# A change to a kernel

A Trainium2 kernel in raw Bass. Each change is traced through the code before it is run; then its result is given, and at the end why.

## The inputs

From the reference program:

~~~python
D_MODEL = 1024
BATCH = 1
SEQ = 256
DEPTH = 1
GRID_W = 64
CTX_LEN = 256
N_MIXERS = 2
CONV_WIDTH = 3
GLA_HEADS = 4
GLA_DK_TOT = D_MODEL // 2
GLA_DV_TOT = D_MODEL
GLA_DK = GLA_DK_TOT // GLA_HEADS
GLA_DV = GLA_DV_TOT // GLA_HEADS
GLA_GATE_RANK = 16
GLA_TAU = 16.0
GLA_CHUNK = 64
D_FF = -(-8 * D_MODEL // (3 * 256)) * 256
N_ADA = 6
EPS = 1e-6
DEPTH_2 = 2
D_FF_2 = 2816
N_NORMS = 6
HEAD_DIM = 64
CONV_CH = 512
CONV_K = 31
SWA_HQ = 8
SWA_HKV = 2
SWA_G = SWA_HQ // SWA_HKV
WINDOW = 128
BLK = 128
FOX_H = 16
AB_IN = 2 * CONV_CH + SWA_HQ * HEAD_DIM + 2 * SWA_HKV * HEAD_DIM
AB_OUT = CONV_CH + SWA_HQ * HEAD_DIM
FOX_IN = 3 * FOX_H * HEAD_DIM + FOX_H
FOX_OUT = FOX_H * HEAD_DIM
NEG = -1e30
_drawn_inputs = setup_inputs
def setup_inputs(seed=0):
    out = dict(first_inputs(seed))
    for name, value in second_inputs(seed + 1).items():
        if name != "x":
            out[name + "_2"] = value
    return out
def setup_inputs(seed=0):
    import zlib
    import numpy as np
    out = dict(_drawn_inputs(seed))
    spreads = {}
    factors = {'norm1_g': 3.016, 'norm2_g': 6.493, 'conv_ln_b_2': 2.976}
    for name, (base, spread) in spreads.items():
        noise = np.random.default_rng([zlib.crc32(name.encode()), seed]).standard_normal(out[name].shape)
        drawn = base * np.exp(spread * noise) if base else spread * noise
        out[name] = __import__('jax').numpy.asarray(drawn.astype(out[name].dtype))
    for name, factor in factors.items():
        out[name] = (out[name] * factor).astype(out[name].dtype)
    return out
~~~

## The kernel

This version passes the check below. Parts that the changes do not touch are left out, as marked.

~~~python
from contextlib import ExitStack
import concourse.bass as bass
from concourse import mybir
ALU = mybir.AluOpType
ACT = mybir.ActivationFunctionType
F32 = mybir.dt.float32
F32R = mybir.dt.float32r
AX_X = mybir.AxisListType.X
P = 128
SEQ = 256
TOKT = SEQ // P
D = 1024
KT = D // P
# ... lines 14 to 17 left out
FF = 2816
FCH = 256
NCH = FF // FCH
FFN_UNITS = 3 * NCH
# ... lines 22 to 30 left out
FOX_H = 16
GRID_W = 64
CONV, FFN0, FFN1, AB, FFN2, FFN3, FOX, FFN4 = range(8)
# ... lines 34 to 54 left out
NORMED = (CONV, FFN0)
# ... lines 56 to 80 left out
def block_program(nc, out, **w):
# ... lines 82 to 103 left out
    with ExitStack() as ctx:
        def sb(name, shape, dt=F32):
            return ctx.enter_context(nc.sbuf_tensor(name, shape, dt))
        def sem(name):
            return ctx.enter_context(nc.semaphore(name))
        ps = ctx.enter_context(nc.psum_tensor("ps", [P, 8, 512], F32))
# ... lines 110 to 114 left out
        xn = sb("xn", [P, TOKT, D])
        xT_pair = sb("xT_pair", [P, 2, KT, SEQ], F32R)
        xT_hi, xT_lo = xT_pair[:, 0, :, :], xT_pair[:, 1, :, :]
        yT_hi = sb("yT_hi", [P, KT, SEQ], F32R)
        yT_lo = sb("yT_lo", [P, KT, SEQ], F32R)
        act_pair = sb("act_pair", [P, 2 * TOKT, FCH])
        sil = act_pair[:, 0:TOKT, :]
        hid = act_pair[:, TOKT:2 * TOKT, :]
        hT_hi = sb("hT_hi", [P, 2, SEQ], F32R)
        hT_lo = sb("hT_lo", [P, 2, SEQ], F32R)
        rows = sb("rows", [P, 4, D])
        ident = sb("ident", [P, P])
# ... lines 127 to 209 left out
        x_landed = [sem(f"x_landed{i}") for i in range(TOKT)]
# ... lines 211 to 241 left out
        ada_row_a = sem("ada_row_a")
# ... lines 243 to 245 left out
        y_tok0 = sem("y_tok0")
# ... lines 247 to 256 left out
        x_mid = sem("x_mid")
        gained = sem("gained")
# ... lines 259 to 265 left out
        xT_hi_ok = sem("xT_hi_ok")
        xT_ok = sem("xT_ok")
        rows_landed = sem("rows_landed")
        out_landed = sem("out_landed")
        up_tok0 = sem("up_tok0")
        sil_done = sem("sil_done")
        hid_done = sem("hid_done")
# ... lines 273 to 278 stand in the diff
        gate_ok = sem("gate_ok")
        sil_wide = sem("sil_wide")
        up_rest_ok = sem("up_rest_ok")
        up_sum = sem("up_sum")
        hid_wide = sem("hid_wide")
        r_ps = sem("r_ps")
# ... lines 285 to 353 left out
        WIDE_BANK = (2, 3, 0, 1)
# ... lines 355 to 367 left out
        def _(sp):
# ... lines 369 to 384 left out
            def load_rows(s):
# ... lines 386 to 390 left out
                sp.dma_start(rows[:, 1, :], post).then_inc(rows_landed, 16)
                if s + 1 in NORMED:
                    sp.dma_start(rows[:, 0, :], norm_row(*PRE_ROW[s + 1])).then_inc(rows_landed, 16)
# ... lines 394 to 456 left out
            sp.dma_start(rows[:, 0, :], w["norm2_g"].to_broadcast([P, D])).then_inc(g2_row_landed, 16)
# ... lines 458 to 511 left out
            for t in range(TOKT):
# ... lines 513 to 516 left out
            sp.wait_ge(out_landed, 16 * 2 * TOKT)
        @block.tensor
        def _(pe):
            def product(o, a_hi, a_lo, b_hi, b_lo, first, last):
                pe.matmul(o, a_hi, b_lo, start=first, stop=False, skip_group_check=True)
                pe.matmul(o, a_hi, b_hi, start=False, stop=False, skip_group_check=True)
                return pe.matmul(o, a_lo, b_hi, start=False, stop=last, skip_group_check=True)
# ... lines 524 to 526 left out
            def tok(t):
                return slice(t * P, (t + 1) * P)
            def turn_x(s, t):
                if s in NORMED:
                    pe.wait_ge(xn_done, xn_count(s, t))
                for h in range(2):
                    if s == FFN1:
                        pe.wait_ge(x_mid, 2 * t + h + 1)
# ... lines 535 to 538 left out
                    for k in range(4):
                        tr = pe.transpose(ps[:, turn_bank(s, t, h), tok(k)], (xn if s in NORMED else x)[:, t, tok(4 * h + k)], ident[:, :])
                    tr.then_inc(xT_ps, 1)
            def keep_warm(count, bank=3):
                for _ in range(count):
                    pe.matmul(ps[:, bank, 0:P], ones[:, :], ones[:, :], start=True, stop=True)
            def fresh_hi(s, n, h, t, bank):
                hi, lo = unit(n)
                pe.wait_ge(xT_hi_ok, 4 * s + 2 * t + h + 1)
                for k in range(4):
                    c = slice(k * 512, (k + 1) * 512)
                    x_k = xT_hi[:, 4 * h + k, tok(t)]
                    pe.matmul(ps[:, bank, :], x_k, lo[:, c], start=h == 0 and k == 0, stop=False, skip_group_check=True)
                    pe.matmul(ps[:, bank, :], x_k, hi[:, c], start=False, stop=False, skip_group_check=True)
            def fresh_lo(s, n, h, t, bank):
                hi, _ = unit(n)
                pe.wait_ge(xT_ok, 4 * s + 2 * t + h + 1)
                for k in range(4):
                    mm = pe.matmul(ps[:, bank, :], xT_lo[:, 4 * h + k, tok(t)], hi[:, k * 512:(k + 1) * 512], start=False,
                                   stop=h == 1 and k == 3, skip_group_check=True)
                return mm
            def first_units(s, banks):
# ... lines 561 to 563 left out
                fresh_hi(s, n, 0, 0, banks[0])
                fresh_lo(s, n, 0, 0, banks[0])
                fresh_hi(s, n + 1, 1, 0, banks[0])
                turn_x(s, 1)
                mm = fresh_lo(s, n + 1, 1, 0, banks[0])
                if s in FFNS:
                    mm.then_inc(up_tok0, 1)
                fresh_hi(s, n, 0, 1, banks[1])
                fresh_lo(s, n, 0, 1, banks[1]).then_inc(w_used, 1)
            def second_unit(s, bank):
                fresh_hi(s, BASE[s] + 1, 1, 1, bank)
                fresh_lo(s, BASE[s] + 1, 1, 1, bank).then_inc(w_used, 1)
            def up_part(n, k0, t, j=0):
                hi, lo = unit(n, j)
                for k in range(4):
                    c = slice(k * 512, (k + 1) * 512)
# ... lines 580 to 589 stand in the diff
                for t in range(TOKT):
                    c = 2 * x_event(s) + t
                    tr = pe.transpose(ps[:, 5, tok(t)], stat[:, 2, c:c + 1].to_broadcast([P, P]), ident[:, :])
                tr.then_inc(r_ps, 1)
            def wide_part(n, u, blocks, j=0):
                hi, lo = unit(n, j)
                for b in blocks:
                    bank = WIDE_BANK[b]
                    cols = [slice(k * 512 + b * P, k * 512 + (b + 1) * P) for k in range(4)]
                    for k in range(4):
                        pe.matmul(ps[:, bank, 0:SEQ], lo[:, cols[k]], xT_hi[:, 4 * u + k, :], start=u == 0 and k == 0, stop=False,
                                  skip_group_check=True)
                    for k in range(4):
                        mm = pe.matmul(ps[:, bank, :].rearrange("p (s c) -> p s c", s=2), hi[:, cols[k]], xT_pair[:, :, 4 * u + k, :],
                                       start=False, stop=u == 1 and k == 3, skip_group_check=True)
                return mm
            def down_part(n, aT_hi, aT_lo, k0, t, first, last, j=0, ks=(0, 1), quick=False):
                hi, lo = unit(n, j)
                for k in ks:
                    for h in range(2):
                        c = slice(k * D + h * 512, k * D + (h + 1) * 512)
                        mm = product(ps[:, 4 + 2 * t + h, :], aT_hi[:, k0 + k, tok(t)], aT_lo[:, k0 + k, tok(t)],
                                     hi[:, c], lo[:, c], first and k == 0, last and k == 1)
                        if quick and k == 1 and h == 0:
                            mm.then_inc(y_first, 1)
                return mm
            def ffn(s):
# ... lines 617 to 622 left out
                def wide_end(j):
                    wide_part(n, 1, (0, 1), j).then_inc(gate_ps, 1)
                    wide_part(n, 1, (2, 3), j).then_inc(w_used, 1)
                    pe.wait_ge(hT_ok, NCH * f + j)
                    down_part(n + 1, hT_hi, hT_lo, 0, 0, isinstance(j, int), False, j)
                    down_part(n + 1, hT_hi, hT_lo, 0, 1, isinstance(j, int), False, j).then_inc(w_used, 1)
# ... lines 629 to 635 stand in the diff
                with pe.Fori(2, NCH - 1) as i:
                    pe.wait_ge(gate_sum, v - 1 + i)
                    wide_part(n - 1, 0, (0, 1), i)
                    pe.wait_ge(up_sum, v - 1 + i)
                    wide_part(n - 1, 0, (2, 3), i).then_inc(w_used, 1)
                    wide_end(i)
                last = n + FFN_UNITS - 1
                pe.wait_ge(gate_sum, v + WIDE)
                pe.wait_ge(up_sum, v + WIDE)
                if s == FFN0:
                    pe.wait_ge(ada_p_done, ADA_CH)
                    gate_row(0)
                up_part(last - 3, 0, 0)
                up_part(last - 3, 0, 1).then_inc(w_used, 1)
                up_part(last - 2, 4, 0).then_inc(up_tok0, 1)
                up_part(last - 2, 4, 1).then_inc(w_used, 1)
                if s == FFN0:
                    pe.wait_ge(ada_row_a, 3)
                    gate_row(1)
# ... lines 655 to 664 stand in the diff
                    turn_x(s + 1, 0)
                down_part(last, yT_hi, yT_lo, 0, 1, False, True, ks=(1,), quick=(s, 1) in QUICK).then_inc(w_used, 1)
            def channel_ks(i, bank, u, hi, lo, k):
                for c in range(4):
                    w_k = [v[:, k * 512 + c * P:k * 512 + (c + 1) * P] for v in (hi, lo)]
                    mm = product(ps[:, bank + c // 2, (c % 2) * SEQ:(c % 2 + 1) * SEQ], *w_k,
# ... lines 671 to 674 left out
            def channel_unit(i, bank, u):
                hi, lo = unit(BASE[CONV] + i)
                for k in range(4):
                    channel_ks(i, bank, u, hi, lo, k)
# ... lines 679 to 687 left out
            def column_sums(bank, pieces, k0):
                for j in range(2):
                    for h in range(2):
                        g = 2 * j + h
                        mm = pe.matmul(ps[32 * g:32 * g + 32, bank, :], cond32[:, k0 + j, :],
# ... lines 693 to 716 left out
            def token_part(n, second, bank, t):
                hi, lo = unit(n)
                for k in range(4):
                    c = slice(k * 512, (k + 1) * 512)
                    kt = 4 * second + k
                    mm = product(ps[:, bank, :], xT_hi[:, kt, tok(t)], xT_lo[:, kt, tok(t)], hi[:, c], lo[:, c],
                                 kt == 0, kt == KT - 1)
                return mm
            def pair_part(n, h, bank):
                hi, lo = unit(n)
                for k in range(4 * h, 4 * h + 4):
                    for c in range(2):
                        w_k = [v[:, k * 256 + c * P:k * 256 + (c + 1) * P] for v in (hi, lo)]
                        mm = product(ps[:, bank, c * SEQ:(c + 1) * SEQ], *w_k, xT_hi[:, k, :], xT_lo[:, k, :],
# ... lines 731 to 753 left out
            def turn_probs(s, i):
                pe.wait_ge(p_done, first_item[s] + i + 1)
                for g in range(2):
                    for b in range(3):
                        tr = pe.transpose(ps[:, item_bank(i) + g, tok(b)], p_of[s][:, i % 2, g, tok(b)], ident[:, :])
                tr.then_inc(pT_psd, 1)
# ... lines 760 to 771 left out
            pe.transpose(ps[:, 5, 0:KT], cond_rows[:, :], ident[0:KT, 0:KT]).then_inc(c_ps, 1)
            keep_warm(18, bank=7)
            pe.wait_ge(cond32_ok, 1)
            for t in range(TOKT):
                pe.wait_ge(xn_done, t + 1)
                for k in range(KT):
                    tr = pe.transpose(ps[:, k // 2, (k % 2) * SEQ + t * P:(k % 2) * SEQ + (t + 1) * P], xn[:, t, tok(k)], ident[:, :])
                    if t == 1 and k % 2:
                        tr.then_inc(xT_ps, 1)
# ... lines 781 to 786 left out
            pe.transpose(ps[:, 7, 0:P], par_rows[:, 1, :], ident[:, :]).then_inc(par_ps, 1)
# ... lines 788 to 831 left out
            for i, tk in ((0, 0), (0, 1), (1, 0), (1, 1), (2, 0), (3, 0), (2, 1), (3, 1)):
# ... lines 833 to 836 left out
                elif i == 3:
                    mm.then_inc(y_tok0, 1)
# ... lines 839 to 850 left out
            def turn_mix_r(s, bank):
                pe.wait_ge(x_rstd, 2 * x_event(s) + 2)
                for t in range(TOKT):
                    tr = pe.transpose(ps[:, bank, tok(t)], token_factor(s, t).to_broadcast([P, P]), ident[:, :])
                tr.then_inc(mix_r_ps, 1)
# ... lines 856 to 859 left out
            def turn_glu(t):
                pe.wait_ge(evac_v, 5 + t)
                for c in range(CCT):
                    tr = pe.transpose(ps[:, t, tok(c)], sig[:, t, tok(c)], ident[:, :])
                tr.then_inc(glu_ps, 1)
# ... lines 865 to 878 left out
            for t in range(TOKT):
                tr = pe.transpose(ps[:, 3, SEQ + t * P:SEQ + (t + 1) * P], v_chan[:, tok(t)], ident[:, :])
            tr.then_inc(vT_ps, 1)
# ... lines 882 to 912 left out
            for t in range(TOKT):
                for c in range(CCT):
                    tr = pe.transpose(ps[:, 6 + t, tok(c)], acc31[:, c, tok(t)], ident[:, :])
                tr.then_inc(ln_ps, 1)
# ... lines 917 to 924 left out
            for t in range(TOKT):
                for c in range(CCT):
                    tr = pe.transpose(ps[:, 6 + c // 2, (c % 2) * SEQ + t * P:(c % 2) * SEQ + (t + 1) * P],
                                      ln_y[:, t, tok(c)], ident[:, :])
                tr.then_inc(lnT_ps, 1)
# ... lines 930 to 932 left out
            down_part(n + 7, yT_hi, yT_lo, 4, 1, True, False).then_inc(w_used, 1)
            down_part(n + 8, yT_hi, yT_lo, 6, 1, False, False).then_inc(w_used, 1)
            pe.wait_ge(yT_ok, 3)
            down_part(n + 9, yT_hi, yT_lo, 0, 0, False, False)
            down_part(n + 10, yT_hi, yT_lo, 2, 0, False, True).then_inc(y_tok0, 1)
            down_part(n + 9, yT_hi, yT_lo, 0, 1, False, False).then_inc(w_used, 1)
            down_part(n + 10, yT_hi, yT_lo, 2, 1, False, True, ks=(0,))
            turn_x(FFN2, 0)
            down_part(n + 10, yT_hi, yT_lo, 2, 1, False, True, ks=(1,)).then_inc(w_used, 1)
# ... lines 942 to 979 left out
            for t in range(TOKT):
                tr = pe.transpose(ps[:, 0, SEQ + t * FOX_H:SEQ + (t + 1) * FOX_H], cT[0:FOX_H, tok(t)], ident[0:FOX_H, 0:FOX_H])
            tr.then_inc(zf_p, 1)
# ... lines 983 to 994 left out
            def out_part(u, t, ks=(0, 1)):
                pe.wait_ge(oT_ok, 4 + 2 * (u - 12) + ks[-1] + 1)
# ... lines 997 to 1001 left out
                elif u == 15:
                    mm.then_inc(y_tok0, 1)
# ... lines 1004 to 1030 left out
        def _(act):
# ... lines 1032 to 1036 left out
            def split(n, j=0, wait_used=True):
# ... lines 1038 to 1044 left out
                if g is None:
                    act.activation(w_hi[:, slot_of(n), :], raw[:, slot_of(n), :], ACT.Copy).then_inc(hi_ready, 1)
# ... lines 1047 to 1063 left out
            def root_y(b, t):
# ... lines 1065 to 1067 left out
                act.wait_ge(w_used if t else y_tok0, weight_count(y_unit(b)) if t else b + 1)
# ... lines 1069 to 1073 left out
            def quick_root(b, t):
# ... lines 1075 to 1080 left out
                act.wait_ge(w_used if t else y_tok0, weight_count(y_unit(b)) if t else b + 1)
# ... lines 1082 to 1104 left out
            def between(b, func=None):
# ... lines 1106 to 1112 left out
                def summed_square(t):
                    c = 2 * FINAL_EVENT + t
                    act.wait_ge(x_mid, 2 * t + 2)
                    act.activation(tmp[:, t, :], x[:, t, :], ACT.Square, scale=D ** -0.5,
                                   accum_out=stat[:, 0, c:c + 1]).then_inc(x_sq, 1)
                def gained_square(t):
                    c = 2 * x_event(s) + t
                    act.wait_ge(gained, t + 1)
# ... lines 1121 to 1124 left out
                if b == CONV:
                    act.wait_ge(ada_row_a, 2)
# ... lines 1127 to 1164 left out
            def ffn(s):
                f, n = ffn_index(s), BASE[s]
                v = weight_count(n)
                def gates(j):
                    for t in range(TOKT):
# ... lines 1170 to 1176 left out
                def turned(j, bank, dst):
                    act.wait_ge(hT_ps, 2 * f + (2 if j else 1))
                    act.activation(dst, ps[:, bank, :].rearrange("p (f c) -> p f c", f=2), ACT.Copy).then_inc(hT_hi_ok, 1)
                def wide(j):
                    split(n + 2, j)
                    act.wait_ge(gate_ps, WIDE * f + j)
                    act.activation(gate_rest, ps[:, 2:4, SEQ:2 * SEQ], ACT.Copy).then_inc(gate_rest_ok, 1)
# ... lines 1184 to 1189 left out
                    act.activation(up_rest, ps[:, 0:2, SEQ:2 * SEQ], ACT.Copy).then_inc(up_rest_ok, 1)
# ... lines 1191 to 1193 left out
                    act.activation(hT_hi[:, :, :], hid, ACT.Copy).then_inc(hT_hi_ok, 1)
# ... lines 1195 to 1197 left out
                if s == FFN0:
# ... lines 1199 to 1202 left out
                if s in FOLDED:
                    act.wait_ge(r_ps, f)
                    act.activation(r_cols, ps[:, 5, 0:SEQ], ACT.Copy).then_inc(r_ok, 1)
                turned(0, 4, hT_hi[:, :, :])
                with act.Fori(1, NCH - 1) as j:
                    wide(j)
                def gate_row(h):
                    act.wait_ge(ada_ps, 4 + h)
                    act.activation(rows[:, 2, h * 512:(h + 1) * 512], ps[:, 3, :], ACT.Copy).then_inc(ada_row_a, 1)
                if s == FFN0:
                    gate_row(0)
                split(n + FFN_UNITS - 1)
                gates(NCH - 1)
# ... lines 1216 to 1222 stand in the diff
            act.dma_start(par_rows[C_B1:C_B1 + 16, 0, :], w["ada_b"][:, 0:2 * D].rearrange("l (r q) -> (l r) q", q=P)).then_inc(par_landed, 16)
            act.wait_ge(consts, 1)
            warm_up(ACT.Silu)
            act.wait_ge(c_ps, 1)
            act.activation(cond[:, :], ps[:, 5, 0:KT], ACT.Silu).then_inc(cond_ready, 1)
            warm_up(ACT.Sqrt)
# ... lines 1229 to 1238 left out
            for t in range(TOKT):
# ... lines 1240 to 1242 left out
            act.activation(xnT[:, 0:2, :].rearrange("p k c -> p (k c)"), ps[:, 0, :], ACT.Copy).then_inc(xnT_first, 1)
            n = BASE[CONV]
            def half_out(q):
                act.wait_ge(half_ps, q + 1)
                act.activation(half_sum, ps[:, 0 if q else 4, :], ACT.Copy).then_inc(half_sb, 1)
            def split_part(i, a):
# ... lines 1249 to 1252 left out
                act.activation(w_hi[:, slot_of(i), c], raw[:, slot_of(i), c], ACT.Copy).then_inc(hi_ready if a else part_hi, 1)
# ... lines 1254 to 1260 left out
            act.activation(par[:, :], ps[:, 6, 0:N_PAR], ACT.Copy).then_inc(par_ready, 1)
# ... lines 1262 to 1280 left out
            def gate_out(h):
# ... lines 1282 to 1284 left out
                act.activation(gate_c[:, :, :].rearrange("p a b -> p (a b)"),
                               ps[:, 6:8, :].rearrange("p b n -> p (b n)"), ACT.Copy).then_inc(evac_a, 1)
# ... lines 1287 to 1292 left out
            def conv_hi(h):
                act.wait_ge(evac_v, 2 * h + 2)
                act.activation(yT_hi[:, 4 * h:4 * h + 4, :], conv_y[:, :, :], ACT.Copy).then_inc(yT_hi_ok, 1)
# ... lines 1296 to 1313 left out
            act.activation(rows[:, 1, :], ps[:, 0:2, :].rearrange("p b n -> p (b n)"), ACT.Copy).then_inc(ada_row_a, 1)
            act.wait_ge(ada_ps, 3)
            act.activation(mod[:, 0, :], ps[:, 2, 0:KT], ACT.Copy).then_inc(ada_row_a, 1)
# ... lines 1317 to 1328 left out
            def probs_out(s, i):
                act.wait_ge(pT_psd, first_item[s] + i + 1)
                act.activation(pT_of[s][:, i % 2, 0, :], ps[:, item_bank(i), 0:384], ACT.Copy).then_inc(pT_okA, 1)
            def outputs_hi(s, i):
                act.wait_ge(o_ps, first_item[s] + i + 1)
                act.activation(yT_hi[:, out_kt[s] + i, :], ps[:, item_bank(i), 0:SEQ], ACT.Copy).then_inc(oT_hi_ok, 1)
# ... lines 1335 to 1340 left out
            def glu_out(t):
                act.wait_ge(glu_ps, t + 1)
                act.activation(glu_y[:, :, t * P:(t + 1) * P],
                               ps[:, t, :].rearrange("p (c n) -> p c n", c=CCT), ACT.Copy).then_inc(evac_a, 1)
# ... lines 1345 to 1348 left out
            def queries_out(u):
                act.wait_ge(w_used, weight_count(n + u))
                i = 2 * (u - 5)
                act.activation(q_ab[:, i:i + 2, :], ps[:, u - 1, :].rearrange("p (a c) -> p a c", a=2),
                               ACT.Copy).then_inc(evac_a, 1)
# ... lines 1354 to 1361 left out
            act.activation(mix_r, ps[:, 3, 0:SEQ], ACT.Copy).then_inc(mix_r_ok, 1)
# ... lines 1363 to 1368 left out
            act.activation(v_chan, ps[:, 3, 0:SEQ], ACT.Copy).then_inc(v_chan_ok, 1)
# ... lines 1370 to 1408 left out
            act.activation(yT_hi[:, 0:4, :], ab_y, ACT.Copy).then_inc(yT_hi_ok, 1)
# ... lines 1410 to 1419 left out
            act.activation(mix_r, ps[:, 1, 0:SEQ], ACT.Copy).then_inc(mix_r_ok, 1)
# ... lines 1421 to 1440 left out
            def fox_queries_out(u):
                act.wait_ge(w_used, weight_count(n + u))
                i = 2 * ((u - 4) // 2)
                act.activation(q_fox[:, i:i + 2, :],
                               ps[:, 4 + u % 4, :].rearrange("p (a c) -> p a c", a=2), ACT.Copy).then_inc(evac_a, 1)
# ... lines 1446 to 1450 left out
            act.activation(zf[:, 6, :], ps[:, 0, SEQ:SEQ + 2 * FOX_H], ACT.Copy, scale=-1.0).then_inc(zf_a, 1)
# ... lines 1452 to 1477 left out
        def _(dve):
# ... lines 1479 to 1483 left out
            def split(n, j=0):
# ... lines 1485 to 1488 left out
                if g is None:
                    dve.tensor_tensor(w_lo[:, slot_of(n), :], raw[:, slot_of(n), :], w_hi[:, slot_of(n), :].bitcast(F32),
                                      ALU.subtract).then_inc(raw_done, 1)
# ... lines 1492 to 1523 left out
            def quick_residual(b, t):
# ... lines 1525 to 1529 left out
                for h in range(2):
                    if h:
                        dve.wait_ge(y_sq, e + 1)
                    dve.scalar_tensor_tensor(tmp[:, t, h * HALF:(h + 1) * HALF], ps[:, 4 + 2 * t + h, :], 1.0 if b == FOX else 0.5,
                                             rows[:, 1, h * HALF:(h + 1) * HALF], ALU.mult, ALU.mult).then_inc(y_gained, 1)
# ... lines 1535 to 1537 left out
                for h in range(2):
                    dve.wait_ge(y_gained, 2 * q + h + 1)
                    dve.scalar_tensor_tensor(x[:, t, h * HALF:(h + 1) * HALF], tmp[:, t, h * HALF:(h + 1) * HALF], stat[:, 2, c:c + 1],
                                             x[:, t, h * HALF:(h + 1) * HALF], ALU.mult, ALU.add).then_inc(x_new, 1)
            def residual(b, t):
# ... lines 1543 to 1545 left out
                if b == FFN0:
                    dve.wait_ge(ada_row_a, 4)
                if b <= FFN0:
                    dve.wait_ge(w_used if t else y_tok0, weight_count(y_unit(b)) if t else b + 1)
                    dve.tensor_tensor(tmp[:, t, :], output(t), rows[:, 2 if b else 1, :], ALU.mult).then_inc(t_done, 1)
                    scale = 1.0
                else:
                    e = 2 * (b - FFN1) + t
                    r = reciprocal_root(STAT_Y + e, y_std, y_rstd, e + 1)
                    dve.scalar_tensor_tensor(tmp[:, t, :], output(t), r, rows[:, 1, :], ALU.mult, ALU.mult).then_inc(t_done, 1)
                    scale = 1.0 if b in (AB, FOX) else 0.5
                dve.wait_ge(t_done, 2 * b + t + 1 - sum(q < (b, t) for q in QUICK))
                for h in range(2):
                    c = slice(h * 512, (h + 1) * 512)
                    o = dve.scalar_tensor_tensor(x[:, t, c], tmp[:, t, c], scale, x[:, t, c], ALU.mult, ALU.add)
                    o.then_inc(x_mid if b == FFN0 else x_new, 1)
            def joined_roots():
# ... lines 1563 to 1565 left out
                link(dve.tensor_scalar(stat[:, 1, c:c + 2], stat[:, 0, f:f + 2], EPS, EPS * EPS, ALU.mult, ALU.add))
# ... lines 1567 to 1571 left out
            def final_x(t):
                f = 2 * FINAL_EVENT + t
                for h in range(2):
                    c = slice(h * 512, (h + 1) * 512)
                    dve.tensor_scalar(x[:, t, c], xn[:, t, c], stat[:, 2, f:f + 1], None, ALU.mult).then_inc(x_new, 1)
            def norm_x(s, t):
                r = rms_x(x_event(s), t)
                dve.scalar_tensor_tensor(xn[:, t, :], x[:, t, :], r, rows[:, 0, :], ALU.mult, ALU.mult).then_inc(xn_done, 1)
            def turned_lo(s, t):
                for h in range(2):
                    at = xT_lo[:, 4 * h:4 * h + 4, t * P:(t + 1) * P]
                    dve.wait_ge(xT_hi_ok, 4 * s + 2 * t + h + 1)
                    if s == FFN0:
                        for k in range(4 * h, 4 * h + 4):
                            o = dve.scalar_tensor_tensor(xT_lo[:, k, t * P:(t + 1) * P], ps[:, turn_bank(s, t, h), (k % 4) * P:(k % 4 + 1) * P],
                                                         mod[:, 0, k:k + 1], xT_hi[:, k, t * P:(t + 1) * P].bitcast(F32),
                                                         ALU.add, ALU.subtract)
                        o.then_inc(xT_ok, 1)
                        continue
                    if s in MIXERS:
                        g = C_MIX + 8 * MIXERS.index(s) + 4 * h
                        for k in range(4):
                            o = dve.scalar_tensor_tensor(xT_lo[:, 4 * h + k, t * P:(t + 1) * P], ps[:, turn_bank(s, t, h), k * P:(k + 1) * P],
                                                         par[:, g + k:g + k + 1], xT_hi[:, 4 * h + k, t * P:(t + 1) * P].bitcast(F32),
                                                         ALU.mult, ALU.subtract)
                        o.then_inc(xT_ok, 1)
                        continue
                    dve.tensor_tensor(at, ps[:, turn_bank(s, t, h), :].rearrange("p (k c) -> p k c", k=4),
                                      xT_hi[:, 4 * h:4 * h + 4, t * P:(t + 1) * P].bitcast(F32), ALU.subtract).then_inc(xT_ok, 1)
            def between(b):
# ... lines 1602 to 1606 left out
                if b == CONV:
                    norm_x(s, 0)
                    residual(b, 1)
                    turned_lo(s, 0)
                    split_piece(n, (0, 1, 2, 3))
                    norm_x(s, 1)
# ... lines 1613 to 1618 stand in the diff
                    turned_lo(s, 1)
                    split(n + 1)
                    joined_roots()
                elif s in UNSCALED:
                    split_piece(n, (0, 1))
                    turned_lo(s, 0)
# ... lines 1625 to 1631 left out
                if s < 8 and b != FFN0:
                    split(n + 1)
            def gate_weights():
# ... lines 1635 to 1637 left out
                dve.tensor_tensor(zf_lo.rearrange("p k (o h) -> p k o h", o=8), zf_8,
                                  zf_hi.bitcast(F32).rearrange("p k (o h) -> p k o h", o=8), ALU.subtract).then_inc(zf_ok, 1)
            def ffn(s):
                f, n = ffn_index(s), BASE[s]
                def hidden(j):
                    for t in range(TOKT):
                        dve.wait_ge(sil_done, 4 * f + t + (3 if j else 1))
                        dve.tensor_tensor(hid[:, t, :], ps[:, t, FCH:2 * FCH], sil[:, t, :], ALU.mult).then_inc(hid_done, 1)
                def turned(j, bank, dst, hi):
                    dve.wait_ge(hT_hi_ok, NCH * f + 1 + j)
                    dve.tensor_tensor(dst, ps[:, bank, :].rearrange("p (f c) -> p f c", f=2), hi.bitcast(F32),
                                      ALU.subtract).then_inc(hT_ok, 1)
                def wide(j):
                    dve.wait_ge(gate_rest_ok, WIDE * f + j)
                    dve.tensor_tensor(gate_s, ps[:, 2:4, 0:SEQ], gate_rest, ALU.add).then_inc(gate_sum, 1)
                    if s in FOLDED:
                        dve.wait_ge(gate_sum, WIDE * f + j)
                        dve.tensor_tensor(gate_s, gate_s, r_cols.rearrange("p (o c) -> p o c", o=1).to_broadcast([P, 2, SEQ]),
                                          ALU.mult).then_inc(gate_ok, 1)
                    split(n + 2, j)
                    dve.wait_ge(hT_ok, NCH * f + j)
                    dve.wait_ge(up_rest_ok, WIDE * f + j)
                    dve.tensor_tensor(hid, ps[:, 0:2, 0:SEQ], up_rest, ALU.add).then_inc(up_sum, 1)
                    dve.wait_ge(up_sum, WIDE * f + j)
                    dve.wait_ge(sil_wide, WIDE * f + j)
                    dve.tensor_tensor(hid, hid, sil, ALU.mult).then_inc(hid_wide, 1)
                    split(n + 3, j)
                    dve.wait_ge(hT_hi_ok, NCH * f + 1 + j)
                    dve.tensor_tensor(hT_lo[:, :, :], hid, hT_hi[:, :, :].bitcast(F32), ALU.subtract).then_inc(hT_ok, 1)
                    split(n + 4, j)
                if s in FOLDED:
                    c = 2 * x_event(s)
                    dve.scalar_tensor_tensor(stat[:, 0, EPS_Y:EPS_Y + 2], stat[:, 1, c:c + 2], EPS, stat[:, 1, c:c + 2],
                                             ALU.mult, ALU.mult).then_inc(eps_y_ok, 1)
# ... lines 1672 to 1674 left out
                turned(0, 4, hT_lo[:, :, :], hT_hi[:, :, :])
                if s == FFN1:
                    for t in range(TOKT):
                        final_x(t)
                if s == FFN2:
                    gate_weights()
                if s in FOLDED:
                    dve.wait_ge(r_ok, f)
                with dve.Fori(1, NCH - 1) as j:
                    wide(j)
# ... lines 1685 to 1691 stand in the diff
                dve.tensor_scalar(xn[:, t, :], x[:, t, :], rms_x(0, t), None, ALU.mult).then_inc(xn_done, 1)
            def modulation(q):
                dve.wait_ge(mod_ps, q + 1)
                c = slice(2 * q, 2 * q + 2)
                sums = ps[:, 1 if q else 5, 0:4].rearrange("p (s c) -> p s c", s=2)
                dve.tensor_tensor(mod[:, :, c], sums, par[:, C_B1:C_B1 + 16].rearrange("p (s c) -> p s c", s=2)[:, :, c],
                                  ALU.add).then_inc(mod_mid, 1)
                dve.wait_ge(mod_mid, q + 1)
                dve.scalar_tensor_tensor(mod[:, 1, c], mod[:, 1, c], 1.0, par[:, C_G1 + 2 * q:C_G1 + 2 * q + 2],
                                         ALU.add, ALU.mult).then_inc(mod_ok, 1)
                dve.wait_ge(mod_ok, q + 1)
            def modulated_lo(b):
                fresh = soft[:, :, :].rearrange("p a b -> p (a b)").rearrange("p (k c) -> p k c", k=2)
                for i, k in enumerate((2 * b, 2 * b + 1)):
                    o = dve.tensor_scalar(fresh[:, i, :], xnT[:, k, :], mod[:, 1, k:k + 1], mod[:, 0, k:k + 1], ALU.mult, ALU.add)
# ... lines 1707 to 1711 left out
                dve.tensor_tensor(xT_lo[:, 2 * b:2 * b + 2, :], fresh, xT_hi[:, 2 * b:2 * b + 2, :].bitcast(F32),
                                  ALU.subtract).then_inc(xT_ok, 1)
            def split_part(i, a, ks=(0, 1)):
# ... lines 1715 to 1718 left out
                for k in ks:
                    c = slice((2 * a + k) * 512, (2 * a + k + 1) * 512)
                    dve.tensor_tensor(w_lo[:, slot_of(i), c], raw[:, slot_of(i), c], w_hi[:, slot_of(i), c].bitcast(F32),
                                      ALU.subtract).then_inc(raw_done if 2 * a + k == 3 else part_lo, 1)
# ... lines 1723 to 1748 left out
            def u_out(h):
                dve.wait_ge(w_used, weight_count(n + (9 if h else 4)))
                dve.wait_ge(evac_a, h + 1)
                for b in range(2):
                    u = dve.tensor_tensor(u_pad[:, 2 * b:2 * b + 2, :, 1:GRID_W + 1],
                                          ps[:, 2 + b, :].rearrange("p (a r c) -> p a r c", a=2, r=4),
                                          gate_c[:, 2 * b:2 * b + 2, :].rearrange("p a (r c) -> p a r c", r=4), ALU.mult)
                u.then_inc(evac_v, 1)
            def outer_taps(h):
                for i, tp in ((0, 0), (1, 2)):
                    for c in range(CCT):
# ... lines 1760 to 1765 left out
                        dve.scalar_tensor_tensor(o, u_pad[:, c, :, tp:tp + GRID_W], par[:, wt:wt + 1], o, ALU.mult, ALU.add).then_inc(tap, 1)
            def conv_out(h):
# ... lines 1768 to 1771 left out
                dve.tensor_tensor(conv_y.rearrange("p a b -> p (a b)"), ps[:, 4:6, :].rearrange("p b n -> p (b n)"),
                                  conv_acc.rearrange("p a b -> p (a b)"), ALU.mult).then_inc(evac_v, 1)
            def conv_lo(h):
                dve.wait_ge(yT_hi_ok, h + 1)
                dve.tensor_tensor(yT_lo[:, 4 * h:4 * h + 4, :], conv_y, yT_hi[:, 4 * h:4 * h + 4, :].bitcast(F32),
                                  ALU.subtract).then_inc(yT_ok, 1)
# ... lines 1778 to 1805 left out
            dve.scalar_tensor_tensor(rows[:, 0, :], ps[:, 0:2, :].rearrange("p b n -> p (b n)"), 1.0, rows[:, 0, :],
                                     ALU.add, ALU.mult).then_inc(ada_row_v, 1)
# ... lines 1808 to 1821 left out
            dve.wait_ge(ada_row_a, 1)
            between(CONV)
            def scaled(s, i, bias, sink=None):
# ... lines 1825 to 1843 left out
                dve.tensor_scalar(soft[:, 1, c:c + 4], soft[:, 0 if sink is None else 4, c:c + 4], -1.0, None,
                                  ALU.mult).then_inc(m_ok, 1)
# ... lines 1846 to 1863 left out
            def outputs_lo(s, i):
                dve.wait_ge(oT_hi_ok, first_item[s] + i + 1)
                dve.tensor_tensor(yT_lo[:, out_kt[s] + i, :], ps[:, item_bank(i), 0:SEQ],
                                  yT_hi[:, out_kt[s] + i, :].bitcast(F32), ALU.subtract).then_inc(oT_ok, 1)
# ... lines 1868 to 1877 left out
            def glu(t):
                dve.scalar_tensor_tensor(sig[:, t, :], ps[:, 6 + t, :], token_factor(AB, t), sig[:, t, :], ALU.mult, ALU.mult).then_inc(evac_v, 1)
# ... lines 1880 to 1890 left out
            for g in range(SWA_HKV):
                r = slice(g * DH, (g + 1) * DH)
                dve.scalar_tensor_tensor(k_ab[r, g, :], ps[r, 2, 0:SEQ], DH ** -0.5, mix_r[r, :], ALU.mult, ALU.mult).then_inc(evac_k, 1)
# ... lines 1894 to 1923 left out
            for t in range(TOKT):
                dve.tensor_scalar(ln_y[:, t, :], ps[:, 6 + t, :], zf[:, 7, 8 * t:8 * t + 1], zf[:, 7, 8 * t + 3:8 * t + 4],
                                  ALU.subtract, ALU.mult).then_inc(ln_out, 1)
            outputs_lo(AB, 3)
            dve.wait_ge(yT_hi_ok, 3)
            dve.tensor_tensor(yT_lo[:, 0:4, :], ab_y, yT_hi[:, 0:4, :].bitcast(F32), ALU.subtract).then_inc(yT_ok, 1)
# ... lines 1930 to 1939 left out
            dve.tensor_tensor(zf_4[:, 0, :], ps[:, 0, 0:SEQ], mix_r, ALU.mult).then_inc(zf_scaled, 1)
            dve.wait_ge(zf_a, 1)
            dve.scalar_tensor_tensor(zf_4[:, 1, :], zf_4[:, 0, :], -1.0, zf_4[:, 0, :], ALU.mult, ALU.min).then_inc(zf_z, 1)
# ... lines 1943 to 1945 left out
            dve.tensor_tensor_scan(cT[:, :], zf_4[:, 2, :], zf_4[:, 3, :], 0.0, ALU.add, ALU.subtract).then_inc(zf_v, 1)
# ... lines 1947 to 1963 left out
            def keys_out(u):
                dve.wait_ge(w_used, weight_count(n + u))
                i = 2 * ((u - 4) // 2)
                dve.scalar_tensor_tensor(k_fox[:, i:i + 2, :], ps[:, 4 + u % 4, :].rearrange("p (a c) -> p a c", a=2), DH ** -0.5,
                                         mix_r_pair, ALU.mult, ALU.mult).then_inc(evac_k, 1)
# ... lines 1969 to 1986 left out
        def _(pool):
# ... lines 1988 to 2001 left out
            link(pool.tensor_tensor(sel[:, 0:2], ident[:, 0:64:32], ident[:, 64:P:32], ALU.add))
# ... lines 2003 to 2033 left out
            def ada_p_chunk(q):
                pool.wait_ge(ada_p_landed[q % 2], 16 * (q // 2 + 1))
                for i in range(2):
                    k = 2 * (q % ADA_CH) + i
                    a = ada_p_slot(q)[:, i, :]
                    link(pool.tensor_scalar(a, a, cond[:, k:k + 1], None, ALU.mult))
# ... lines 2040 to 2060 left out
            pool.wait_ge(ada_ps, 3)
            pool.wait_ge(xT_ok, 4 * FFN0 + 4)
            ada_p_section(1)
            load_ada_p(ADA_CH)
            load_ada_p(ADA_CH + 1)
            for q in range(ADA_CH, 2 * ADA_CH):
# ... lines 2067 to 2075 stand in the diff
            pool.memset(rep[:, :, :, REP_W - 2:REP_W], 0.0).then_inc(pads, 1)
            dist_i = pT_ab[:, 0, 0, :].bitcast(mybir.dt.int32)
            dist = pT_ab[:, 0, 1, :]
            pool.iota(dist_i[:, 0:P], pattern=[[-1, P]], base=0, channel_multiplier=1)
            link(pool.iota(dist_i[:, P:3 * P], pattern=[[-1, 2 * P]], base=P, channel_multiplier=1))
            link(pool.tensor_copy(dist, dist_i))
            for h in range(SWA_HQ):
                slope = 2.0 ** (-8.0 * (h + 1) / SWA_HQ)
                b0, b1 = alibi[:, h, 0:P], alibi[:, h, P:3 * P]
                link(pool.tensor_scalar(alibi[:, h, :], dist, -slope, None, ALU.mult))
# ... lines 2086 to 2095 left out
            for h in range(2):
                o = pool.tensor_tensor(tap_w[h].rearrange("p m g c -> p (m g) c"),
                                       cw[:, 4 * h:4 * h + 4, :].rearrange("p m (g o) -> p (m g) o", o=1).to_broadcast([P, 4 * CG, 32]),
                                       mask32[:, :].rearrange("p (o c) -> p o c", o=1).to_broadcast([P, 4 * CG, 32]), ALU.mult)
# ... lines 2100 to 2124 left out
~~~

## The check

Each version is built for the chip and then run in the instruction-level simulator with its race detector on. The run must end, and the outputs must be finite and agree with the reference within bounds. A version can fail by a data race, a semaphore race, a deadlock, NaN or inf, wrong values, a read of memory that it has not written, or a refusal by the build. The simulator fills memory that was never written with NaN and refuses most reads of bytes that still belong to an earlier tile.

## Change 1, to the kernel above

~~~diff
--- before.py
+++ after.py
@@ -273,6 +273,8 @@
         hT_ps = sem("hT_ps")
         hT_hi_ok = sem("hT_hi_ok")
         hT_ok = sem("hT_ok")
+        last_hi = sem("last_hi")
+        last_lo = sem("last_lo")
         gate_ps = sem("gate_ps")
         gate_rest_ok = sem("gate_rest_ok")
         gate_sum = sem("gate_sum")
@@ -580,10 +582,12 @@
                     mm = product(ps[:, t, :], xT_hi[:, k0 + k, tok(t)], xT_lo[:, k0 + k, tok(t)], hi[:, c], lo[:, c],
                                  k0 + k == 0, k0 + k == KT - 1)
                 return mm
-            def turn_hid(bank):
+            def turn_hid(banks, rows_out=False):
                 for f in range(2):
+                    if rows_out and f == 1:
+                        pe.wait_ge(ada_row_a, 4)
                     for t in range(TOKT):
-                        tr = pe.transpose(ps[:, bank, f * SEQ + t * P:f * SEQ + (t + 1) * P], hid[:, t, tok(f)], ident[:, :])
+                        tr = pe.transpose(ps[:, banks[f], f * SEQ + t * P:f * SEQ + (t + 1) * P], hid[:, t, tok(f)], ident[:, :])
                 tr.then_inc(hT_ps, 1)
             def turn_r(s):
                 pe.wait_ge(x_rstd, 2 * x_event(s) + 2)
@@ -629,7 +633,7 @@
                 wide_part(n - 1, 0, (0, 1), 1)
                 pe.wait_ge(hid_done, 4 * f + 2)
                 wide_part(n - 1, 0, (2, 3), 1).then_inc(w_used, 1)
-                turn_hid(4)
+                turn_hid((4, 4))
                 if s in FOLDED:
                     turn_r(s)
                 wide_end(1)
@@ -655,10 +659,12 @@
                 pe.wait_ge(hT_ok, NCH * (f + 1) - 1)
                 down_part(last - 1, hT_hi, hT_lo, 0, 0, False, False, ks=(0,))
                 pe.wait_ge(hid_done, 4 * f + 4)
-                turn_hid(2)
+                turn_hid((2, 3), s == FFN0)
                 down_part(last - 1, hT_hi, hT_lo, 0, 0, False, False, ks=(1,))
+                pe.wait_ge(last_lo, f + 1)
+                down_part(last, yT_hi, yT_lo, 0, 0, False, True, ks=(0,))
                 pe.wait_ge(hT_ok, NCH * (f + 1))
-                down_part(last, yT_hi, yT_lo, 0, 0, False, True).then_inc(y_tok0, 1)
+                down_part(last, yT_hi, yT_lo, 0, 0, False, True, ks=(1,)).then_inc(y_tok0, 1)
                 down_part(last - 1, hT_hi, hT_lo, 0, 1, False, False).then_inc(w_used, 1)
                 down_part(last, yT_hi, yT_lo, 0, 1, False, True, ks=(0,))
                 if s + 1 in UNSCALED:
@@ -1216,7 +1222,9 @@
                 if s == FFN0:
                     gate_row(1)
                 warm_up(ACT.Sqrt)
-                turned(NCH - 1, 2, yT_hi[:, 0:2, :])
+                act.wait_ge(hT_ps, 2 * f + 2)
+                act.activation(yT_hi[:, 0, :], ps[:, 2, 0:SEQ], ACT.Copy).then_inc(last_hi, 1)
+                act.activation(yT_hi[:, 1, :], ps[:, 3, SEQ:2 * SEQ], ACT.Copy).then_inc(hT_hi_ok, 1)
                 split(n + FFN_UNITS)
             act.dma_start(cond_rows[:, :], w["c"].rearrange("b (r q) -> (b r) q", q=P)).then_inc(c_landed, 16)
             act.dma_start(par_rows[C_G1:C_G1 + 8, 0, :], w["norm1_g"].rearrange("l (r q) -> (l r) q", q=P)).then_inc(par_landed, 16)
@@ -1613,6 +1621,8 @@
                     turned_lo(s, 1)
                 elif b == FFN0:
                     split_piece(n, (0, 1))
+                    dve.wait_ge(x_mid, 2)
+                    dve.tensor_tensor(xn[:, 0, :], x[:, 0, :], rows[:, 1, :], ALU.mult).then_inc(gained, 1)
                     turned_lo(s, 0)
                     split_piece(n, (2, 3))
                     residual(b, 1)
@@ -1685,7 +1695,10 @@
                 split(n + FFN_UNITS - 1)
                 dve.wait_ge(hT_ok, NCH * f + NCH - 1)
                 hidden(NCH - 1)
-                turned(NCH - 1, 2, yT_lo[:, 0:2, :], yT_hi[:, 0:2, :])
+                dve.wait_ge(last_hi, f + 1)
+                dve.tensor_tensor(yT_lo[:, 0, :], ps[:, 2, 0:SEQ], yT_hi[:, 0, :].bitcast(F32), ALU.subtract).then_inc(last_lo, 1)
+                dve.wait_ge(hT_hi_ok, NCH * (f + 1))
+                dve.tensor_tensor(yT_lo[:, 1, :], ps[:, 3, SEQ:2 * SEQ], yT_hi[:, 1, :].bitcast(F32), ALU.subtract).then_inc(hT_ok, 1)
                 split(n + FFN_UNITS)
             n = BASE[CONV]
             for t in range(TOKT):
@@ -2067,9 +2080,9 @@
                 ada_p_chunk(q)
                 if q + 2 < 2 * ADA_CH:
                     load_ada_p(q + 2)
-            for t in range(TOKT):
-                pool.wait_ge(x_mid, 2 * t + 2)
-                pool.tensor_tensor(xn[:, t, :], x[:, t, :], rows[:, 1, :], ALU.mult).then_inc(gained, 1)
+            pool.wait_ge(x_mid, 4)
+            pool.wait_ge(gained, 1)
+            pool.tensor_tensor(xn[:, 1, :], x[:, 1, :], rows[:, 1, :], ALU.mult).then_inc(gained, 1)
             pool.wait_ge(ada_ps, 5)
             pool.wait_ge(x_rstd, 2 * x_event(FFN1) + 2)
             pool.memset(rep[:, :, :, 0:CONV_K - 1], 0.0)
~~~

### Trace

1. Hunks in order.
 - Two semaphores, `last_hi` and `last_lo`, are added.
 - `turn_hid` takes a pair of banks and, with `rows_out`, waits `ada_row_a` 4 before f=1.
 - The first call becomes `turn_hid((4, 4))`.
 - The tail call becomes `turn_hid((2, 3), s == FFN0)`, and the t=0 down product of unit `last` is split into ks 0 and ks 1 around a `last_lo` wait and a `hT_ok` wait.
 - ACT replaces `turned(NCH - 1, ...)` by two copies, from bank 2 columns 0:256 and bank 3 columns 256:512.
 - DVE in `between(FFN0)` takes over `xn[:, 0, :] = x * rows[:, 1, :]`, incrementing `gained`.
 - DVE replaces its last `turned` by two subtractions.
 - Pool keeps only `xn[:, 1, :]`, after `x_mid` 4 and `gained` 1.

2. Layout of the first `turn_hid`. With banks (4,4) the destinations are f·256 + t·128 in bank 4, as before. For the tail, f=0 fills bank 2 columns 0..255 and f=1 fills bank 3 columns 256..511. ACT reads `ps[:, 2, 0:SEQ]` and `ps[:, 3, SEQ:2 * SEQ]`, and DVE reads the same two ranges. Each is [128,256], matching `yT_hi[:, 0, :]` and `yT_hi[:, 1, :]`. No unwritten column is read.

3. Is bank 3 free when f=1 writes it? In the wide loop its readers are ACT `gate_rest` (`ps[:, 2:4, SEQ:2*SEQ]`) and DVE `gate_s`. PE passes `pe.wait_ge(gate_sum, v + WIDE)` beforehand, and `gate_s` itself follows `gate_rest_ok`, so both reads are finished. The tail `up_part` writes only banks 0 and 1. For FFN0 the ACT `gate_row(h)` also reads `ps[:, 3, :]`. `ada_row_a` counts 1 and 2 in the conv block, then 3 and 4 from the gate rows. `pe.wait_ge(ada_row_a, 4)` therefore comes after the second gate row's read. Without that wait PE would meet ACT in bank 3; with it, the order holds.

4. Can that new wait close a cycle? PE issues its `gate_row(1)` before `turn_hid`. ACT reaches its own `gate_row(1)` after `gates(NCH - 1)`, which needs the `up_part` results PE has already issued, and it does so before waiting on `hT_ps`. PE's wait thus needs only earlier PE work and ACT work that does not depend on the transposes. For FFN1 to FFN4 `rows_out` is false. No cycle appears.

5. Bank conflicts during evacuation. The single `tr.then_inc(hT_ps, 1)` sits on the last transpose. The Trainium skill's TensorE page states that matmuls start and complete in program order, so `hT_ps` 2f+2 covers bank 2 as well. ACT reads bank 2 and raises `last_hi`; DVE reads bank 2 only after `last_hi` f+1, while ACT may be reading bank 3. DVE reads bank 3 only after `hT_hi_ok` NCH·(f+1), raised by that ACT copy. PE is meanwhile in banks 4 to 7. No two engines share a bank at one time.

6. Counts. NCH=11. Per FFN, `hT_hi_ok` gets 1 from `turned(0)`, 9 from j=1..9 and 1 from the new second copy: 11. Before, DVE waited NCH·f+1+10, which equals NCH·(f+1). `hT_ok` likewise gets 11. For f=0, PE waits `last_lo` 1 then `hT_ok` 11; for f=2, 3 and 33; for f=4, 5 and 55. `last_hi` and `last_lo` have one producer and one increment per FFN. ACT raises `last_hi` and `hT_hi_ok` separately, and each DVE wait names its own. These numbers agree.

7. Does PE read `yT` early? With ks=(0,), `down_part` reads `yT_hi[:, 0]` and `yT_lo[:, 0]` only. `last_lo` implies DVE's subtraction, and that implies `last_hi`. ks=(1,) follows `hT_ok`, which implies both slot-1 writes. The start flags stay false; `last and k == 1` puts the stop only in the second call, in both halves. The later t=1 calls come after the `hT_ok` wait. Weight unit `last` is split by ACT before `gates` and by DVE before `hidden`, ahead of both new waits, so the earlier `unit(last)` use asks for nothing that sits behind PE.

8. Reuse of banks 2 and 3 afterwards: `turn_x(s + 1, 0)` is issued later on PE, after `hT_ok`, so both DVE reads (and the ACT reads they waited on) are over whichever bank `turn_bank` returns.

9. The DVE product. `dve.wait_ge(x_mid, 2)` needs `residual(FFN0, 0)` earlier on the same queue. That line is among the omitted ones at the head of `between`. The following `turned_lo(s, 0)` needs PE's `turn_x(FFN1, 0)`, which waits `x_mid` 1 and 2, while the printed `residual(b, 1)` comes later; token 0's residual must therefore precede. With it, the wait also settles the same-engine read after write on `x[:, 0, :]`.

10. Was anyone still using `xn[:, 0, :]`? PE's FFN0 transposes ended long before: DVE's FFN0 `turned_lo` consumed them. Should the ada chunks share these bytes, the residual's `ada_row_a` 4 follows the second gate row, whose inputs are those Pool chunks. That chain orders DVE after them.

11. Who filled `rows[:, 1, :]`? `load_rows` writes it by DMA with `rows_landed`, and the old Pool loop printed only an `x_mid` wait beside its read. If `residual` holds the landing wait (its first three lines are left out), DVE is covered. If Pool held its own earlier wait in an omitted part, DVE would lack one. The printed lines do not decide this. The old read's local order came through `x_mid`, a DVE signal, which favours the first reading. It remains the open risk.

12. `gained` now has two incrementers. DVE raises it to 1; Pool waits `gained` 1 before raising it to 2. So `gained_square(0)` at ≥1 can be met only by DVE's increment, and `gained_square(1)` at ≥2 means both. The two increments are ordered. Pool's `x_mid` 4 needs `residual(b, 1)`, which sits after the DVE product and waits on nothing from Pool's product: no cycle. `final_x` reads `xn[:, 1]` behind statistics from ACT, which waited `gained` 2.

13. Legality: the DVE subtractions have one PSUM and one SBUF input, and the product has two SBUF inputs, both starting at partition 0. ACT writes F32R outputs as the old copy did. Whether two more semaphores fit cannot be counted from the printed lines.

14. Forecast: no printed line leads to a fault. The riskiest new access inside the FFN is the bank-3 transpose for FFN0, closed by `pe.wait_ge(ada_row_a, 4)`. The remaining doubt is DVE's read of `rows[:, 1, :]` without a visible landing wait, a possible race. A pass is expected.

Verdict before the run: it passes the check (chance of passing: 82 in 100).

### Result

The version passed the check. It also gave the right result on a Trainium2 chip.

## Why change 1 passed

A near version failed with a data race:

~~~text
PsumBankConflict: PSUM bank conflict (core 0): DVE READ(ps) and the earlier Activation READ(ps) both use PSUM bank 2, partitions 0-31, and nothing orders them: the earlier instruction is Activation instruction #171 and engine DVE is only synchronized with Activation instructions through #170.
Prior Instruction I-5344 : ACT Activation out=[dt.float32r@yT_hi_set+256:[[2048, 128], [1, 256]]] in=[dt.float32@ps_set+1280:[[4096, 128], [1, 256]], 0, 1, 0] func=ActivationFunctionType.Copy  update:S[hT_hi_ok]++1
[cut]
~~~

From that version to this one (the hunks that bear on the fault; one other is left out):

~~~diff
--- before.py
+++ after.py
@@ -583,8 +583,10 @@
                                  k0 + k == 0, k0 + k == KT - 1)
                 return mm
-            def turn_hid(bank):
+            def turn_hid(banks, rows_out=False):
                 for f in range(2):
+                    if rows_out and f == 1:
+                        pe.wait_ge(ada_row_a, 4)
                     for t in range(TOKT):
-                        tr = pe.transpose(ps[:, bank, f * SEQ + t * P:f * SEQ + (t + 1) * P], hid[:, t, tok(f)], ident[:, :])
+                        tr = pe.transpose(ps[:, banks[f], f * SEQ + t * P:f * SEQ + (t + 1) * P], hid[:, t, tok(f)], ident[:, :])
                 tr.then_inc(hT_ps, 1)
             def turn_r(s):
@@ -658,5 +660,5 @@
                 down_part(last - 1, hT_hi, hT_lo, 0, 0, False, False, ks=(0,))
                 pe.wait_ge(hid_done, 4 * f + 4)
-                turn_hid(2)
+                turn_hid((2, 3), s == FFN0)
                 down_part(last - 1, hT_hi, hT_lo, 0, 0, False, False, ks=(1,))
                 pe.wait_ge(last_lo, f + 1)
@@ -1223,5 +1225,5 @@
                 act.wait_ge(hT_ps, 2 * f + 2)
                 act.activation(yT_hi[:, 0, :], ps[:, 2, 0:SEQ], ACT.Copy).then_inc(last_hi, 1)
-                act.activation(yT_hi[:, 1, :], ps[:, 2, SEQ:2 * SEQ], ACT.Copy).then_inc(hT_hi_ok, 1)
+                act.activation(yT_hi[:, 1, :], ps[:, 3, SEQ:2 * SEQ], ACT.Copy).then_inc(hT_hi_ok, 1)
                 split(n + FFN_UNITS)
             act.dma_start(cond_rows[:, :], w["c"].rearrange("b (r q) -> (b r) q", q=P)).then_inc(c_landed, 16)
@@ -1697,5 +1699,5 @@
                 dve.tensor_tensor(yT_lo[:, 0, :], ps[:, 2, 0:SEQ], yT_hi[:, 0, :].bitcast(F32), ALU.subtract).then_inc(last_lo, 1)
                 dve.wait_ge(hT_hi_ok, NCH * (f + 1))
-                dve.tensor_tensor(yT_lo[:, 1, :], ps[:, 2, SEQ:2 * SEQ], yT_hi[:, 1, :].bitcast(F32), ALU.subtract).then_inc(hT_ok, 1)
+                dve.tensor_tensor(yT_lo[:, 1, :], ps[:, 3, SEQ:2 * SEQ], yT_hi[:, 1, :].bitcast(F32), ALU.subtract).then_inc(hT_ok, 1)
                 split(n + FFN_UNITS)
             n = BASE[CONV]
~~~

The place most likely to break is the evacuation of the last hidden tile. ACT's two copies run back to back, and DVE starts its first subtraction after `last_hi`, which only the first copy raises. DVE therefore reads bank 2 while ACT's second copy may still run. What keeps this right is that the second half sits elsewhere: `turn_hid((2, 3), s == FFN0)` puts f=1 into bank 3, and ACT reads it with `ps[:, 3, SEQ:2 * SEQ]`.

The near version kept both halves in bank 2. Its message names ACT's copy `out=[dt.float32r@yT_hi_set+256...]`, the one that raises `hT_hi_ok`, as the earlier access. DVE was synchronized with ACT only through #170, and that copy is #171. The DVE instruction is not printed; likely it is the subtraction after `last_hi`. The columns differ, but the PSUM page's rule is per bank and quadrant, reads against reads included, and the message applies it.

The kernel before the change used one ACT copy and one DVE wait on `hT_hi_ok`, so DVE's read did not overlap ACT's.

Moving to bank 3 makes a new neighbour: FFN0's gate row, read by ACT from `ps[:, 3, :]`. `pe.wait_ge(ada_row_a, 4)` orders PE's transpose after that read. No run of a version with f=1 in bank 3 and without this wait is shown.

The trace in hindsight. The forecast was right. Step 5 decided it: DVE reads bank 2 after `last_hi` while ACT may be in bank 3, which is the separation whose absence the near version's message reports. Step 3 closed the gate-row hazard in bank 3, and step 6's totals, 1 + 9 + 1 = 11 per FFN, recount correctly. Steps 9 and 11 rested on left-out lines: token 0's residual at the head of `between`, and the landing wait for `rows[:, 1, :]`. The simulator pass, race detector on, settles the step 11 doubt for the check, and the build settles step 13's semaphore count.

To carry over. When one PSUM evacuation is split so that a second engine starts after the first half, check that the halves lie in different banks, and that the new bank's earlier readers are waited for before the write.
